# A change to a kernel

A Trainium2 kernel in Tile for eight cores. Each change is traced through the code before it is run; then its result is given, and at the end why.

## The inputs

From the reference program:

~~~python
D_MODEL = 2048
BATCH = 1
SEQ = 256
DEPTH = 1
ATT_WIDTH = D_MODEL // 2
ATT_HEAD_DIM = 64
ATT_HEADS = ATT_WIDTH // ATT_HEAD_DIM
ATT_KV_HEADS = 4
ATT_KV_WIDTH = ATT_KV_HEADS * ATT_HEAD_DIM
WINDOW = 128
ATT_BLOCK = 128
ML_WIDTH = D_MODEL // 2
ML_HEADS = 4
ML_HEAD_DIM = ML_WIDTH // ML_HEADS
ML_CHUNK = 64
CONV_WIDTH = 4
F_BIAS_LO = 3.0
F_BIAS_HI = 6.0
N_BRANCHES = 2
PEER_HEADS = 8
N_KEYS = 128
N_EXPERTS = N_KEYS * N_KEYS
PEER_KEY_DIM = 128
PEER_TOPK_HALF = 16
PEER_TOPK = 16
PEER_TOKEN_BLOCK = 128
EPS = 1e-6
NEG_INF = -1e30
IN_SIZES = (ATT_WIDTH, ATT_KV_WIDTH, ATT_KV_WIDTH,
            ML_WIDTH, ML_WIDTH, ML_WIDTH, ML_WIDTH, ML_HEADS, ML_HEADS,
            N_BRANCHES * D_MODEL)
IN_WIDTH = sum(IN_SIZES)
F_OFFSET = ATT_WIDTH + 2 * ATT_KV_WIDTH + 4 * ML_WIDTH + ML_HEADS
kernel_name = "hybrid_swa_mlstm_peer_block"
_drawn_inputs = setup_float32
def setup_float32(seed: int = 0) -> dict:
    key = jax.random.key(0)
    ks = jax.random.split(key, 20)
    f32 = jnp.float32
    def nrm(k, shape, scale):
        return jax.random.normal(k, shape, f32) * scale
    Dp = DEPTH
    b_in = nrm(ks[3], (Dp, IN_WIDTH), 0.02)
    b_in = b_in.at[:, F_OFFSET:F_OFFSET + ML_HEADS].add(jnp.linspace(F_BIAS_LO, F_BIAS_HI, ML_HEADS))
    return {
        "x": nrm(ks[0], (BATCH, SEQ, D_MODEL), 1.0),
        "norm_mix_g": 1.0 + nrm(ks[1], (Dp, D_MODEL), 0.02),
        "w_in": nrm(ks[2], (Dp, D_MODEL, IN_WIDTH), D_MODEL ** -0.5),
        "b_in": b_in,
        "conv_w": nrm(ks[4], (Dp, CONV_WIDTH, 2 * ML_WIDTH), CONV_WIDTH ** -0.5),
        "conv_b": nrm(ks[5], (Dp, 2 * ML_WIDTH), 0.02),
        "q_norm_g": 1.0 + nrm(ks[6], (Dp, ATT_HEAD_DIM), 0.02),
        "k_norm_g": 1.0 + nrm(ks[7], (Dp, ATT_HEAD_DIM), 0.02),
        "sinks": nrm(ks[8], (Dp, ATT_HEADS), 0.5),
        "ml_norm_g": 1.0 + nrm(ks[9], (Dp, ML_WIDTH), 0.02),
        "w_proj_att": nrm(ks[10], (Dp, ATT_WIDTH, D_MODEL), ATT_WIDTH ** -0.5),
        "w_proj_ml": nrm(ks[11], (Dp, ML_WIDTH, D_MODEL), ML_WIDTH ** -0.5),
        "w_out": nrm(ks[12], (Dp, D_MODEL, D_MODEL), D_MODEL ** -0.5),
        "norm_ffn_g": 1.0 + nrm(ks[13], (Dp, D_MODEL), 0.02),
        "w_peer_q": nrm(ks[14], (Dp, D_MODEL, PEER_HEADS * 2 * PEER_KEY_DIM), D_MODEL ** -0.5),
        "peer_keys": nrm(ks[15], (Dp, PEER_HEADS, 2, N_KEYS, PEER_KEY_DIM), PEER_KEY_DIM ** -0.5),
        "peer_u": nrm(ks[16], (Dp, N_EXPERTS, D_MODEL), D_MODEL ** -0.5),
        "peer_v": nrm(ks[17], (Dp, N_EXPERTS, D_MODEL), PEER_HEADS ** -0.5),
    }
def setup_float32(seed=0):
    import zlib
    import numpy as np
    out = dict(_drawn_inputs(seed))
    spreads = {}
    factors = {'norm_mix_g': 2.693,
     'conv_b': 36.402,
     'q_norm_g': 6.733,
     'k_norm_g': 6.597,
     'sinks': 143.628,
     'ml_norm_g': 15.082,
     'norm_ffn_g': 13.741}
    for name, (base, spread) in spreads.items():
        noise = np.random.default_rng([zlib.crc32(name.encode()), seed]).standard_normal(out[name].shape)
        drawn = base * np.exp(spread * noise) if base else spread * noise
        out[name] = __import__('jax').numpy.asarray(drawn.astype(out[name].dtype))
    for name, factor in factors.items():
        out[name] = (out[name] * factor).astype(out[name].dtype)
    return out
def setup_inputs():
    return {k: jnp.asarray(v).astype(jnp.bfloat16) for k, v in setup_float32(0).items()}
~~~

## The kernel

This version passes the check below. Parts that the changes do not touch are left out, as marked.

~~~python
import numpy as np
# ... lines 2 to 7 stand in the diff
U32 = mybir.dt.uint32
A = mybir.AluOpType
ACT = mybir.ActivationFunctionType
AX = mybir.AxisListType
EIGHT = ("core_a", "core_b", "hbm")
GROUPS = [list(range(8))]
EPS = 1e-6
NEG = -1e30
def input_shard_spec():
    return {
        "sinks": (None, EIGHT),
        "ml_norm_g": (None, EIGHT),
# ... lines 20 to 22 left out
        "norm_ffn_g": (None, EIGHT),
# ... lines 24 to 26 left out
        "peer_v": (None, EIGHT, None),
    }
def kernel(tc: tile.TileContext, ins: dict, outs: list) -> None:
    nc = tc.nc
    V, S, G, T, D = nc.vector, nc.scalar, nc.gpsimd, nc.tensor, nc.sync
    out = outs[0]
    x = ins["x"][0]
    w_in = ins["w_in"][0]
    b_in = ins["b_in"]
    pid = D.partition_id()
    head = pid // 2
    S_pid = S.partition_id()
# ... lines 39 to 50 stand in the diff
        sel_np[c, c // 2] = 1.0
        sel_np[c, 4 + c // 2] = 1.0
        half_np[c, c % 2] = 1.0
    tab_d = nc.inline_tensor(np.concatenate([sel_np, half_np], axis=1), name="core_tab")
    ET = mybir.EngineType
    with (
        tc.sbuf_pool(name="keep", bufs=1) as kp,
        tc.psum_pool(name="pm", bufs=4) as pm,
        tc.psum_pool(name="pt", bufs=2) as pt,
        tc.psum_pool(name="pu", bufs=2) as pu,
    ):
        def sb(shape, dt, name, tag=None):
            return kp.tile(shape, dt, name=name, tag=tag or name)
        def bank(name):
            return pm.tile([128, 512], F32, name=name, tag="bank")
        identb = sb([128, 128], BF, "identb")
        V.memset(identb[:], 1.0)
        G.affine_select(out=identb[:], in_=identb[:], pattern=[[-1, 128]], compare_op=A.is_equal,
                        fill=0.0, base=0, channel_multiplier=1)
        uT = [sb([128, 16, 128], BF, f"uT{e}") for e in range(4)]
        uA = sb([128, 16, 640], BF, "uA")
        uB = sb([128, 16, 896], BF, "uB")
        uT += [uA[:, :, j * 128:(j + 1) * 128] for j in range(5)] + [uB[:, :, j * 128:(j + 1) * 128] for j in range(7)]
        xownT = sb([128, 2, 256], BF, "xownT")
        owner = sb([128, 2], F32, "owner")
        sbc = sb([128, 256], F32, "sbc")
        scol = sb([128, 2], F32, "scol")
        r1 = sb([128, 2], F32, "r1")
# ... lines 79 to 85 stand in the diff
        ysum = sb([128, 8, 4], F16, "ysum")
        early = tc.sbuf_pool(name="early", bufs=1)
        ep = early.__enter__()
        def se(shape, dt, name, tag=None):
            return ep.tile(shape, dt, name=name, tag=tag or name)
        def after(inst, gate):
            if gate is not None:
                tc.add_manual_dep(inst.ins, gate.ins.name,
                                  mybir.DependencyInfo(mybir.DependencyClass.Sync, mybir.DependencyReason.DATA),
                                  reason="paced load")
        def wload(dst, c0, n, q=D, a=0, b=16):
            return q.dma_start(out=dst, in_=w_in[a * 128:b * 128, bass.ds(c0, n)].rearrange("(k p) c -> p k c", p=128))
        def u_load(e, gate=None):
            after(D.dma_start(out=uT[e][:].rearrange("p k f -> p (k f)"),
                              in_=ins["peer_u"][0, e * 128:(e + 1) * 128, :]), gate)
        def u_flip(e, act_only=False, halves=(0, 1)):
            for hf in halves:
                ps = (pu if hf == 0 else pm).tile([128, 8, 128], BF, name="ups", tag="up" if hf == 0 else "bank")
                for k in range(8):
                    g_ = T.transpose(ps[:, k, :], uT[e][:, hf * 8 + k, :], identb[:])
                if hf == 0 and not act_only:
                    V.tensor_copy(uT[e][:, 0:8, :], ps[:])
                else:
                    S.copy(uT[e][:, hf * 8:(hf + 1) * 8, :], ps[:])
            return g_
        ms = tc.manual_schedule(engines={ET.PE, ET.Activation, ET.SP, ET.DVE})
        ms.__enter__()
        xTr = se([128, 16, 256], BF, "xTr", "x_e1")
# ... lines 114 to 120 stand in the diff
        def rows(q, dst, src):
# ... lines 122 to 155 stand in the diff
        hsel = tab[:, 8:10]
        gqk = se([128, 2, 64], BF, "gqk")
        G.dma_start(out=gqk[:, 0, :], in_=ins["q_norm_g"][0:1, :].partition_broadcast(128))
        G.dma_start(out=gqk[:, 1, :], in_=ins["k_norm_g"][0:1, :].partition_broadcast(128))
        G.dma_start(out=brow[0:1, 256:264], in_=b_in[0:1, 5632:5640])
# ... lines 161 to 169 stand in the diff
        epsc = se([128, 1], F32, "epsc")
        V.memset(epsc[:], EPS)
        warm = pu.tile([128, 512], F32, name="warm", tag="up")
        for _ in range(11):
            T.matmul(warm[:], lhsT=inv_d[:, 0:128], rhs=inv_d[:], start=True, stop=True)
        def columns(dst, src, n):
            pps = pt.tile([128, n], BF, name="pps", tag="tp")
            T.transpose(pps[:], src[:], identb[0:n, 0:n])
            V.tensor_copy(dst[:], pps[:])
        gcol = se([128, 16], F32, "gcol")
        pss = bank("pss")
        for a, b, e in ((0, 1, V), (1, 2, S), (2, 5, V), (5, 7, S), (7, 10, V), (10, 12, S), (12, 14, V), (14, 15, S), (15, 16, V)):
            if e is V:
# ... lines 183 to 189 left out
                    T.transpose(gps_[:], grow[:], identb[0:16, 0:16])
        V.tensor_copy(gcol[:], gps_[:])
        rbx = se([128, 256], F32, "rbx")
        S.activation(rbx[:], pss[:, 0:256], ACT.Abs_reciprocal_sqrt, bias=epsc[:])
        xT = se([128, 16, 256], F16, "xT")
        xr = se([128, 9, 256], F32, "xr", "w_e")
        nx = 0
        for k in range(16):
            if k % 2 == 1 or k == 8:
                (G if k in (3, 7, 11, 15) else V).tensor_tensor(out=xr[:, nx, :], in0=xTr[:, k, :], in1=rbx[:], op=A.mult)
                S.activation(xT[:, k, :], xr[:, nx, :], ACT.Copy, scale=gcol[:, k:k + 1])
                nx += 1
# ... lines 202 to 259 stand in the diff
            G.memset(t_[:], 1.0)
            G.affine_select(out=t_[:], in_=t_[:], pattern=[[-1, 128]], compare_op=A.is_equal,
                            fill=0.0, base=0, channel_multiplier=1)
        trih = sb([128, 256], F16, "trih")
        G.memset(trih[:], 1.0)
        G.affine_select(out=trih[:, 0:128], in_=trih[:, 0:128], pattern=[[1, 128]], compare_op=A.is_ge,
                        fill=0.0, base=0, channel_multiplier=-1)
        ntrih = sb([128, 256], F16, "ntrih")
        V.tensor_scalar(out=ntrih[:], in0=trih[:], scalar1=-1.0, scalar2=None, op0=A.mult)
        ninf = sb([128, 1], F32, "ninf")
        G.memset(ninf[:], -3e38)
        mbig = sb([128, 256], F32, "mbig")
        G.memset(mbig[:], 0.0)
        G.affine_select(out=mbig[:, 0:128], in_=mbig[:, 0:128], pattern=[[1, 128]], compare_op=A.is_ge,
                        fill=1e30, base=0, channel_multiplier=-1)
        mattn = sb([128, 2, 256], BF, "mattn")
        G.memset(mattn[:], 0.0)
        for h in range(2):
            G.affine_select(out=mattn[:, h, 0:128], in_=mattn[:, h, 0:128], pattern=[[1, 128]],
                            compare_op=A.is_gt, fill=NEG, base=0, channel_multiplier=-1)
            G.affine_select(out=mattn[:, h, 128:256], in_=mattn[:, h, 128:256], pattern=[[-1, 128]],
                            compare_op=A.is_ge, fill=NEG, base=0, channel_multiplier=1)
        onesh = sb([128, 128], F16, "onesh")
        G.memset(onesh[:], 1.0)
        onesb = sb([128, 128], BF, "onesb")
        G.memset(onesb[:], 1.0)
        onesf = sb([128, 128], F32, "onesf")
        G.memset(onesf[:], 1.0)
        iota2 = sb([128, 128, 2], F16, "iota2")
        G.iota(iota2[:], pattern=[[1, 128], [0, 2]], base=0, channel_multiplier=0,
               allow_small_or_imprecise_dtypes=True)
        iota16 = sb([128, 16], F16, "iota16")
        G.iota(iota16[:], pattern=[[1, 16]], base=0, channel_multiplier=0,
# ... lines 293 to 305 stand in the diff
        rr3 = se([128, 2, 3], F32, "rr3")
        gqs = se([128, 64], F32, "gqs")
        gks = se([128, 64], F32, "gks")
        ift = se([128, 2, 8], F32, "ift")
        snk = se([128, 2], F32, "snk")
        nf = se([128, 2], F32, "nf")
# ... lines 312 to 323 stand in the diff
            else:
                atqs[t] = pu.tile([128, 512], F32, name="atqs", tag="up")
            ps = atps[t] if a > 0 else atqs[t]
            for k in range(16):
                T.matmul(ps[:, a:b], lhsT=xT[:, k, t * 128:(t + 1) * 128], rhs=wat[:, k, a:b], start=k == 0, stop=False)
            T.matmul(ps[:, a:b], lhsT=onesb[:], rhs=brow[:, a:b], start=False, stop=True)
        def att_proj(t):
            att_mm2(t, 128, 264)
            ps = atps[t]
            V.tensor_tensor(out=ift[:, t, :], in0=ps[:, 256:264], in1=sel, op=A.mult)
            V.tensor_reduce(out=iff[:, t, :], in_=ift[:, t, :].rearrange("p (a b) -> p a b", b=4), axis=AX.X, op=A.add)
            V.scalar_tensor_tensor(out=nf[:, t:t + 1], in0=iff[:, t, 1:2], scalar=-1.0, in1=iff[:, t, 1:2], op0=A.mult, op1=A.min)
            V.tensor_scalar(out=mf[:, t:t + 1], in0=iff[:, t, 1:2], scalar1=0.0, scalar2=None, op0=A.min)
        def att_sq(t):
            S.activation(sq3[:, t, 0:128], atqs[t][:, 0:128], ACT.Square, scale=0.125)
        def att_rms(t):
            V.tensor_reduce(out=ss3[:, t, :], in_=sq3[:, t, :].rearrange("p (h d) -> p h d", d=64), axis=AX.X, op=A.add)
            S.activation(rr3[:, t, :], ss3[:, t, :], ACT.Ln, bias=epsc[:])
            S.activation(rr3[:, t, :], rr3[:, t, :], ACT.Exp, scale=-0.5)
        def att_qk(t):
            ps = atps[t]
            for h in range(2):
                V.scalar_tensor_tensor(out=qd[:, t, h * 64:(h + 1) * 64], in0=atqs[t][:, h * 64:(h + 1) * 64],
                                       scalar=rr3[:, t, h:h + 1], in1=gqs[:], op0=A.mult, op1=A.mult)
            V.scalar_tensor_tensor(out=kd[:, t, 0, 0:64], in0=ps[:, 128:192], scalar=rr3[:, t, 2:3], in1=gks[:],
                                   op0=A.mult, op1=A.mult)
            V.tensor_copy(kd[:, t, 1, 64:128], kd[:, t, 0, 0:64])
        lfh = se([128, 2, 2], F16, "lfh")
        ifh = se([128, 2, 2], F16, "ifh")
        def split16(dst, src):
# ... lines 354 to 363 stand in the diff
        S.activation(sq3[:, 0, 128:192], atps[0][:, 128:192], ACT.Square, scale=0.125)
        S.activation(nf[:], nf[:], ACT.Exp)
        S.activation(nf[:], nf[:], ACT.Ln, bias=1.0)
        split16(ifh, iff[:, :, 0])
        V.tensor_scalar(out=gqs[:], in0=gqk[:, 0, :], scalar1=0.125, scalar2=None, op0=A.mult)
        V.tensor_copy(gks[:], gqk[:, 1, :])
        V.tensor_tensor(out=lf[:], in0=mf[:], in1=nf[:], op=A.subtract)
        split16(lfh, lf[:])
        S.copy(va[:, 1, :], atps[1][:, 192:256])
        S.activation(sq3[:, 1, 128:192], atps[1][:, 128:192], ACT.Square, scale=0.125)
        att_mm2(0, 0, 128)
        att_sq(0)
        att_rms(0)
        att_mm2(1, 0, 128)
# ... lines 378 to 390 stand in the diff
        D.dma_start(out=wpa, in_=ins["w_proj_att"][0].rearrange("(k p) c -> p k c", p=128))
        D.dma_start(out=wpm, in_=ins["w_proj_ml"][0].rearrange("(k p) c -> p k c", p=128))
        D.dma_start(out=wq_p[:], in_=ins["w_peer_q"][0].rearrange("(k p) c -> p k c", p=128))
        att_qk(1)
        pF = bank("pF")
        pG = bank("pG")
        def over(col):
            return col.to_broadcast([128, 128])
        def decay_sum(ps, tri, last):
            for p in range(2):
                T.matmul(ps[:, 0:256], lhsT=over(lfh[:, p, 0:1]), rhs=tri[:], start=p == 0, stop=False)
# ... lines 402 to 417 left out
        V.tensor_tensor_scan(out=cb[:], data0=pF[:, 0:256], data1=ninf[:].to_broadcast([128, 256]), initial=-3e38, op0=A.max, op1=A.max)
        acol = se([128, 2], F32, "acol")
        atmp = se([128, 2, 128], F32, "atmp")
        for t in range(2):
            V.scalar_tensor_tensor(out=atmp[:, t, :], in0=pF[:, t * 128:128 + t * 128], scalar=1.0, in1=identf[:],
                                   op0=A.mult, op1=A.mult, accum_out=acol[:, t:t + 1])
        Dm = se([128, 384], F32, "Dm")
        V.scalar_tensor_tensor(out=Dm[:, 0:256], in0=cb[:], scalar=acol[:, 0:1], in1=mbig[:], op0=A.subtract, op1=A.max)
        V.scalar_tensor_tensor(out=Dm[:, 256:384], in0=cb[:, 128:256], scalar=acol[:, 1:2], in1=mbig[:, 0:128],
                               op0=A.subtract, op1=A.max)
        S.activation(Dm[:], Dm[:], ACT.Exp, scale=-1.0)
        for t in range(2):
# ... lines 430 to 443 stand in the diff
        gps = {}
        def gate_mm(j, a=0, b=16):
            w = wg0 if j < 2 else wg1
            if a == 0:
                gps[j] = bank("gps") if j == 2 else pu.tile([128, 512], F32, name="gps", tag="up")
            for k in range(a, b):
                g_ = T.matmul(gps[j][:, 0:256], lhsT=w[:, k, (j % 2) * 128:(j % 2 + 1) * 128], rhs=xT[:, k, :], start=k == 0, stop=k == 15)
            return g_
        pn = [se([128, 2, 256], F16, f"pn{t}") for t in range(2)]
        scp, mxs, ess, pes, zs = {}, {}, {}, {}, {}
        def att_mm(t):
            nk = 128 if t == 0 else 256
            mo = 128 if t == 0 else 0
            ps = scp[t] = bank("sps")
            for h in range(2):
                o_ = ps[:, h * nk:(h + 1) * nk]
                T.matmul(o_, lhsT=identb[:], rhs=mattn[:, h, mo:256], start=True, stop=False)
                T.matmul(o_, lhsT=qT[:, t * 128:(t + 1) * 128],
                         rhs=kT[:, h, 0:nk], start=False, stop=True)
        def att_max(t):
# ... lines 464 to 470 left out
            V.tensor_tensor(out=es[:], in0=snk[:], in1=mx[:], op=A.add)
        def att_exp(t):
# ... lines 473 to 476 left out
            for h in range(2):
                S.activation(pe_[:, h, 0:nk], ps[:, h * nk:(h + 1) * nk], ACT.Exp, bias=mx[:, h:h + 1], accum_out=z[:, h:h + 1])
            S.activation(es[:], es[:], ACT.Exp)
        def att_norm(t):
            nk = 128 if t == 0 else 256
            z = zs[t]
            V.tensor_tensor(out=z[:], in0=z[:], in1=ess[t][:], op=A.add)
# ... lines 484 to 494 left out
            return pT
        def att_av(t, pT):
            nkt = 1 + t
            for h in range(2):
                for j in range(nkt):
                    T.matmul(pav[h * 64:(h + 1) * 64, t * 128:(t + 1) * 128], lhsT=va[:, j, :], rhs=pT[:, h * nkt + j, :],
                             start=j == 0, stop=j == nkt - 1)
        att_mm(1)
        V.tensor_copy(snk[:], snk_b[:])
        att_max(1)
        att_mm(0)
# ... lines 506 to 513 stand in the diff
        def o_mm(a, b):
            for k in range(a, b):
                T.matmul(pO[:, 0:256], lhsT=wo[:, k, :], rhs=xT[:, k, :], start=k == 0, stop=k == 15)
        o_mm(0, 5)
        att_max(0)
        pD = bank("pD")
        T.matmul(pD[:, 0:256], lhsT=onesh[:], rhs=Sc[:, 0:256], start=True, stop=False)
        T.matmul(pD[:, 128:256], lhsT=onesh[:], rhs=Sc[:, 256:384], start=False, stop=True)
        T.matmul(pD[:, 256:512], lhsT=onesb[:], rhs=sqn[:, 0:256], start=True, stop=False)
        T.matmul(pD[:, 256:512], lhsT=onesb[:], rhs=sqn[:, 256:512], start=False, stop=True)
        o_mm(5, 16)
        hn = se([128, 256], F32, "hn")
        hn2 = se([128, 256], F32, "hn2")
        dd = se([128, 256], F32, "dd")
        R = se([128, 256], F32, "R")
        so = se([128, 256], F32, "so")
        send1 = se([128, 2, 256], F16, "send1")
        V.tensor_scalar(out=hn[:], in0=pN[:, 0:256], scalar1=hsel[:, 0:1], scalar2=None, op0=A.mult)
# ... lines 532 to 535 left out
        V.tensor_tensor(out=dd[:], in0=dd[:], in1=em[:], op=A.max)
        V.scalar_tensor_tensor(out=dd[:], in0=dd[:], scalar=EPS, in1=dd[:], op0=A.mult, op1=A.mult)
        V.scalar_tensor_tensor(out=R[:], in0=pD[:, 256:512], scalar=1.0 / 256.0, in1=dd[:], op0=A.mult, op1=A.add)
        V.tensor_scalar(out=R[:], in0=R[:], scalar1=1e-18, scalar2=1e18, op0=A.max, op1=A.min)
        S.activation(R[:], R[:], ACT.Ln)
        V.tensor_scalar(out=so[:], in0=pO[:, 0:256], scalar1=lcol[:, 0:1], scalar2=-40.0, op0=A.add, op1=A.max)
        S.activation(so[:], so[:], ACT.Exp, scale=-1.0)
        S.activation(so[:], so[:], ACT.Ln, bias=1.0)
# ... lines 544 to 549 left out
        V.scalar_tensor_tensor(out=hn2[:], in0=pN[:, 256:512], scalar=hsel[:, 1:2], in1=hn[:], op0=A.mult, op1=A.add)
        V.scalar_tensor_tensor(out=R[:], in0=R[:], scalar=0.5, in1=so[:], op0=A.mult, op1=A.add)
        S.activation(R[:], R[:], ACT.Exp, scale=-1.0)
        pav = bank("pav")
        att_av(1, pT1)
        att_av(0, pT0)
        S.copy(send1[:, 0, :], pav[:, 0:256])
        V.scalar_tensor_tensor(out=send1[:, 1, :], in0=hn2[:], scalar=lcol[:, 5:6], in1=R[:], op0=A.mult, op1=A.mult)
        with nc.allow_low_precision(reason="a sum with one nonzero term"):
            V.tensor_reduce(out=fold[:], in_=identb[:].rearrange("p (r q) -> p q r", r=8), axis=AX.X, op=A.add)
        V.tensor_scalar(out=owner[:], in0=hsel, scalar1=tab[:, 3:4], scalar2=None, op0=A.mult)
        gbh = se([128, 4], F32, "gbh")
        V.tensor_scalar(out=gbh[:], in0=lcol[:, 1:5], scalar1=0.5, scalar2=None, op0=A.mult)
# ... lines 563 to 567 left out
        V.tensor_scalar(out=sd[:], in0=r1[:], scalar1=1.0, scalar2=None, op0=A.add)
        V.reciprocal(sd[:], sd[:])
        V.tensor_tensor(out=scol[:], in0=sd[:], in1=r1[:], op=A.mult)
        V.tensor_scalar(out=sbc[:], in0=rbx[:], scalar1=1.0, scalar2=None, op0=A.add)
        V.reciprocal(sbc[:], sbc[:])
        V.tensor_tensor(out=sbc[:], in0=sbc[:], in1=rbx[:], op=A.mult)
        e1 = se([128, 8, 2, 256], F16, "e1", "x_e1")
        with tc.collective(replica_groups=GROUPS, shared_outs=[e1[:]], sems=1) as cc:
            n = cc.remote_dma_broadcast_einops(e1[:], send1[:], remote_sem=cc.sems[0], repeat="R p a f -> S p R a f")
            cc.wait_inc(cc.sems[0], n, acquire=[e1[:]])
            sent = cc.last_trigger
        gate = gate_mm(1, 5, 16)
        after(D.dma_start(out=wou[:], in_=ins["w_out"][0].rearrange("(k p) c -> p k c", p=128)), gate)
        S.preload_act_table_set("gelu_and_others")
        def gate_tanh(j, src):
            S.activation(gt[:, j, :], src, ACT.Tanh, bias=gbh[:, j:j + 1], scale=0.5)
# ... lines 584 to 592 left out
        def merge(m):
            c_ = slice(m * 256, (m + 1) * 256)
            pA = bank("pA")
            pM = bank("pM")
            for k in range(8):
                T.matmul(pA[:, 0:256], lhsT=wpa[:, k, m * 128:(m + 1) * 128], rhs=e1[:, k, 0, :], start=k == 0, stop=k == 7)
            V.scalar_tensor_tensor(out=mg1[:, c_], in0=gt[:, m, :], scalar=1.0, in1=pA[:, 0:256], op0=A.add, op1=A.mult)
            for k in range(8):
                g_ = T.matmul(pM[:, 0:256], lhsT=wpm[:, k, m * 128:(m + 1) * 128], rhs=e1[:, k, 1, :], start=k == 0, stop=k == 7)
                if m == 0 and k == 0:
                    u_load(1, g_)
            V.scalar_tensor_tensor(out=mg2[:, c_], in0=gt[:, 2 + m, :], scalar=1.0, in1=pM[:, 0:256], op0=A.add, op1=A.mult)
            V.tensor_tensor(out=send2[:, m, :], in0=mg1[:, c_], in1=mg2[:, c_], op=A.add)
        e2 = se([128, 2, 8, 256], F16, "e2", "x_e2")
        with tc.collective(replica_groups=GROUPS, shared_outs=[e2[:]], sems=2) as cc:
            for m in range(2):
                merge(m)
                ns[m] = cc.remote_dma_broadcast_einops(e2[:, m], send2[:, m, :], remote_sem=cc.sems[m], repeat="R p f -> S p R f")
            sent = cc.last_trigger
            for m in range(2):
                cc.wait_inc(cc.sems[m], ns[m], acquire=[e2[:, m]])
# ... lines 614 to 617 left out
        S.copy(xownT[:].rearrange("p m (t q) -> p (m t) q", t=2), pxo[:])
        u_flip(0)
        gate = u_flip(1)
        u_load(2, gate)
        u_load(3)
        keys = se([128, 2, 128], BF, "keys")
        D.dma_start(out=keys[:], in_=ins["peer_keys"][0, 0].rearrange("c n k -> n c k"))
        pO2 = [bank(f"pO2{m}") for m in range(2)]
        zt = se([128, 2, 256], F32, "zt", "t2_2")
# ... lines 627 to 633 left out
        for m in range(2):
            V.scalar_tensor_tensor(out=x2[:, m, :], in0=pO2[m][:, 0:256], scalar=0.5, in1=xownT[:, m, :], op0=A.mult, op1=A.add)
# ... lines 636 to 640 left out
        pq = bank("pq")
# ... lines 642 to 646 left out
        S.copy(keysT[:], pkT[:])
        with tc.collective(replica_groups=GROUPS, shared_outs=[yall[:], ysum[:]], sems=3) as cc:
            for m in range(2):
                ns[m] = cc.remote_dma_broadcast_einops(yall[:, m], send3[:, m * 256:(m + 1) * 256], remote_sem=cc.sems[m],
# ... lines 651 to 657 left out
            ns[2] = cc.remote_dma_broadcast_einops(ysum[:], send3[:, 512:516], remote_sem=cc.sems[2], repeat="R p f -> S p R f")
            sent = cc.last_trigger
            for m in range(2):
                cc.wait_inc(cc.sems[m], ns[m], acquire=[yall[:, m]])
            cc.wait_inc(cc.sems[2], ns[2], acquire=[ysum[:]])
        D.dma_start_transpose(out=uA[:], in_=ins["peer_u"][0, 512:1152, :])
        D.dma_start_transpose(out=uB[:], in_=ins["peer_u"][0, 1152:2048, :])
        early.__exit__(None, None, None)
        late = tc.sbuf_pool(name="late", bufs=1)
        lp = late.__enter__()
# ... lines 668 to 670 left out
        def v_load(n, gate=None):
            q, b = n // 4, n % 4
            after(D.dma_start(out=vt[:, 4 * b:4 * b + 4, q * 512:(q + 1) * 512],
                              in_=ins["peer_v"][0, b * 512:(b + 1) * 512, q * 512:(q + 1) * 512].rearrange("(i p) f -> p i f", p=128)), gate)
# ... lines 675 to 678 left out
        V.tensor_reduce(out=ss4[:], in_=ysum[:].rearrange("p r t -> p t r"), axis=AX.X, op=A.add)
        V.tensor_tensor(out=ss2[:], in0=ss4[:, 0:2], in1=ss4[:, 2:4], op=A.add)
        V.scalar_tensor_tensor(out=se2[:], in0=scol[:], scalar=EPS, in1=scol[:], op0=A.mult, op1=A.mult)
        V.scalar_tensor_tensor(out=ss2[:], in0=ss2[:], scalar=1.0 / 8.0, in1=se2[:], op0=A.mult, op1=A.add)
        G.tensor_tensor(out=r2[:], in0=ss2[:], in1=phalf[:, 0:2], op=A.pow)
        r2h = sl([128, 2], F32, "r2h")
        V.tensor_scalar(out=r2h[:], in0=r2[:], scalar1=0.5, scalar2=None, op0=A.mult)
        rdg = sl([128, 2, 128], F16, "rdg")
        prb = bank("prb")
# ... lines 688 to 690 left out
        gate = None
        pqp = [bank("pqp") for c in range(2)]
# ... lines 693 to 700 left out
        for c in range(2):
            S.copy(qpT[:, c, :], pqp[c][:, 0:256])
# ... lines 703 to 709 left out
        def scores():
            psc = bank("psc")
# ... lines 712 to 715 left out
            for t in range(2):
                S.copy(sc[:, 2 * t:2 * t + 2, :].rearrange("p a n -> p (a n)"), psc[:, t * 256:(t + 1) * 256])
# ... lines 718 to 734 left out
        def topk():
# ... lines 736 to 741 left out
            for t in range(2):
                V.tensor_tensor(out=cand[:, t, :].rearrange("p (a b) -> p a b", b=16),
                                in0=tv[:, 2 * t, :].unsqueeze(2).to_broadcast([128, 16, 16]),
                                in1=tv[:, 2 * t + 1, :].unsqueeze(1).to_broadcast([128, 16, 16]), op=A.add)
# ... lines 746 to 752 left out
            for t in range(2):
                S.activation(ge[:, t, :], cv[:, t, :], ACT.Tanh, bias=nmx[:, t:t + 1], scale=r2h[:, t:t + 1])
# ... lines 755 to 764 left out
            V.tensor_scalar(out=gd[:], in0=ge[:], scalar1=-1.0, scalar2=1.0, op0=A.mult, op1=A.add)
# ... lines 766 to 769 left out
            for t in range(2):
                V.scalar_tensor_tensor(out=ge[:, t, :], in0=ge[:, t, :], scalar=1.0, in1=gd[:, t, :], op0=A.add, op1=A.mult,
                                       accum_out=zg[:, t:t + 1])
            with nc.allow_low_precision(reason="a sum with one nonzero integer below 128"):
                for t in range(2):
                    V.tensor_reduce(out=pk[:, t, 0:2, :], in_=eq[:, 2 * t:2 * t + 2], axis=AX.X, op=A.add)
# ... lines 776 to 781 left out
        Wt = sb([128, 8, 16, 32], F16, "Wt", "y_WA")
        Ws = sl([128, 8, 16, 32], F16, "Ws")
        WA = [None, None]
        def route():
# ... lines 786 to 791 left out
            with tc.collective(replica_groups=GROUPS, shared_outs=[ijg[:]], sems=1) as cc:
                n = cc.remote_dma_broadcast_einops(ijg[:].rearrange("p c f -> p (c f)"), send4[:].rearrange("p s c f -> p s (c f)"),
                                                   remote_sem=cc.sems[0], rearrange="R p S f -> S (R p) f")
                cc.wait_inc(cc.sems[0], n, acquire=[ijg[:]])
                return cc.last_trigger
        Am = sb([128, 16, 128, 2], F16, "Am", "wq_Am")
# ... lines 798 to 805 left out
        def w_mm(q):
# ... lines 807 to 810 left out
            (V.tensor_copy if q == 7 else S.copy)(Ws[:, :, :, q * 4:q * 4 + 4].rearrange("p s i t -> p t (s i)"), pw[:])
        x2t = sl([128, 2, 256], F32, "x2t")
        x2r = []
        def x2_rows():
# ... lines 815 to 820 left out
            S.copy(x2t[:].rearrange("p t f -> p (t f)"), px[:].rearrange("p t m f -> p (t m f)"))
            for t in range(2):
                dst = x2r[t][:].rearrange("p (r f) -> p r f", r=8)
                with tc.collective(replica_groups=GROUPS, shared_outs=[dst], sems=1) as cc:
                    n = cc.remote_dma_broadcast_einops(dst, x2t[:, t, :], remote_sem=cc.sems[0], rearrange="R (S p) f -> S p R f")
                    cc.wait_inc(cc.sems[0], n, acquire=[dst])
        def w_send():
            with tc.collective(replica_groups=GROUPS, shared_outs=[Wt[:]], sems=1) as cc:
                n = cc.remote_dma_broadcast_einops(Wt[:].rearrange("p s i t -> p s (i t)"), Ws[:].rearrange("p s i t -> p s (i t)"),
                                                   remote_sem=cc.sems[0], rearrange="R p S f -> S p R f")
                cc.wait_inc(cc.sems[0], n, acquire=[Wt[:]])
                return cc.last_trigger
        def mix(t, a, b):
            if a == 0:
                WA[t] = sb([128, 16, 128], F16, f"WA{t}", f"uT{2 + t}")
# ... lines 836 to 841 left out
        for i in range(16):
            ps = bank("aps")
            gate = None
            for k in range(16):
                g_ = T.matmul(ps[:, 0:256], lhsT=uT[i][:, 2 * (k % 8) + k // 8, :], rhs=xs[:, k // 8, k % 8, :],
                              start=k == 0, stop=k == 15)
                gate = gate or g_
# ... lines 849 to 859 left out
            for r in range(V_AT.get(i, 0)):
                v_load(nv, gate if nv else sent)
                nv += 1
            S.activation(act[:, i, :], ps[:, 0:256], ACT.Gelu)
            if i == W_AT[-1][0] + 1:
                for n in range(nv, 16):
                    v_load(n, gate)
        mix(0, 0, 12)
        oR = [sb([128, 2048], BF, f"oR{t}", f"uT{t}") for t in range(2)]
        ends = sb([128, 4, 2048], BF, "ends", "uA")
        oTs = sb([128, 2, 2048], BF, "oTs", "uB")
# ... lines 871 to 873 left out
        def down(t, q, mid={}):
            ps = bank("ops")
# ... lines 876 to 879 left out
            (S.copy if q % 2 else V.tensor_copy)(oT[t][:, q * 512:(q + 1) * 512], ps[:])
        def scatter(cc, j, t, a, b):
            return cc.remote_dma_broadcast_einops(oR[t][:, a:b], oT[t][:, a:b], remote_sem=cc.sems[j],
                                                  rearrange="R (S p) f -> S (R p) f")
        def gather(cc, j, t, a, b):
            return cc.remote_dma_broadcast_einops(fall[t][:, a:b], fin[t][:, a:b], remote_sem=cc.sems[j],
                                                  repeat="R p f -> S (R p) f")
        def store(t, a, b):
            D.dma_start(out=out[0, t * 128:(t + 1) * 128, a:b], in_=fall[t][:, a:b])
        def chunk(t, c):
            return lambda: reduce_rows(t, c * 512, c * 512 + 512)
        def reduce_rows(t, a, b):
            for c in range(a, b, 512):
# ... lines 893 to 895 left out
                V.tensor_tensor(out=fin[t][:, c:e], in0=ps[0:16, 0:e - c], in1=x2r[t][:, c:e], op=A.add)
# ... lines 897 to 903 left out
        with tc.collective(replica_groups=GROUPS, shared_outs=[oR[0][:]], sems=1) as cc:
            n = scatter(cc, 0, 0, 0, 2048)
            cc.wait_inc(cc.sems[0], n, acquire=[oR[0][:]])
        down(1, 0, {10: chunk(0, 0), 14: chunk(0, 1)})
        down(1, 1, {2: chunk(0, 2), 6: chunk(0, 3)})
        with tc.collective(replica_groups=GROUPS, shared_outs=[fall[0], oR[1][:, 0:1024]], sems=2) as cc:
            n = gather(cc, 0, 0, 0, 2048)
            n2 = scatter(cc, 1, 1, 0, 1024)
            cc.wait_inc(cc.sems[0], n, acquire=[fall[0]])
            store(0, 0, 2048)
            cc.wait_inc(cc.sems[1], n2, acquire=[oR[1][:, 0:1024]])
        down(1, 2, {11: chunk(1, 0), 15: chunk(1, 1)})
        BLOCKS = ((1664, 256), (1920, 128))
        part = [sb([128, 8, n], BF, f"part{j}", ("wq_Am", "y_WA")[j]) for j, (c, n) in enumerate(BLOCKS)]
        def down_block(c, n, direct, mid={}):
            ps = bank("obs")
# ... lines 920 to 923 left out
            if not direct:
                S.copy(oT[1][:, c:c + n], ps[:, 0:n])
                return
            for a in range(c, c + n, 128):
                j, m = divmod(a - 1536, 256)
                V.scalar_tensor_tensor(out=oT[1][:, a:a + 128], in0=x2t[:, 1, m:m + 128], scalar=owner[:, j:j + 1],
                                       in1=ps[:, a - c:a - c + 128], op0=A.mult, op1=A.add)
        def gather_block(cc, j):
            c, n = BLOCKS[j]
            return cc.remote_dma_broadcast_einops(part[j][:], oT[1][:, c:c + n], remote_sem=cc.sems[j + 2], repeat="R p f -> S p R f")
        def sum_block(j):
# ... lines 935 to 938 left out
            (V.tensor_copy if j else S.copy)(fall[1][:, c:c + n], ps[:, 0:n])
            store(1, c, c + n)
        down_block(1536, 128, False)
        with tc.collective(replica_groups=GROUPS, shared_outs=[fall[1][:], oR[1][:, 1024:1664], part[0][:], part[1][:]], sems=5) as cc:
# ... lines 943 to 946 left out
            cc.wait_inc(cc.sems[0], nA, acquire=[fall[1][:, 0:1024]])
            store(1, 0, 1024)
            cc.wait_inc(cc.sems[1], nB, acquire=[oR[1][:, 1024:1664]])
# ... lines 950 to 953 left out
            cc.wait_inc(cc.sems[2], n0, acquire=[part[0][:]])
            sum_block(0)
            cc.wait_inc(cc.sems[3], n1, acquire=[part[1][:]])
            sum_block(1)
            cc.wait_inc(cc.sems[4], nC, acquire=[fall[1][:, 1024:1664]])
            store(1, 1024, 1664)
        ms.__exit__(None, None, None)
        late.__exit__(None, None, None)
~~~

## The check

Each version is built for the chip and then run in the instruction-level simulator with its race detector on. The run must end, and the outputs must be finite and agree with the reference within bounds. A version can fail by a data race, a semaphore race, a deadlock, NaN or inf, wrong values, a read of memory that it has not written, or a refusal by the build. The simulator fills memory that was never written with NaN and refuses most reads of bytes that still belong to an earlier tile. Tile gives a tile its slot at its first write; tiles of one tag take their slots in the order in which the code first writes them, while other ready work may be reordered; a deadlock over slots is found when the kernel is built.

## Change 1, to the kernel above

~~~diff
--- before.py
+++ after.py
@@ -2,6 +2,8 @@
 import concourse.bass as bass
 import concourse.tile as tile
 from concourse import mybir
+from concourse.libnrt import get_dma_mask_from_physical
+from concourse.replica_groups import get_cc_xor_peer_info
 F32 = mybir.dt.float32
 F16 = mybir.dt.float16
 BF = mybir.dt.bfloat16
@@ -39,12 +41,7 @@
     S_head = S_pid // 2
     G_pid = G.partition_id()
     G_head = G_pid // 2
-    G_pid = G.partition_id()
-    G_head = G_pid // 2
-    G_pid = G.partition_id()
-    G_head = G_pid // 2
-    G_pid = G.partition_id()
-    G_head = G_pid // 2
+    D_qk, S_qk, G_qk = (p % 2 * 1024 + p // 2 * 256 for p in (pid, S_pid, G_pid))
     sel_np = np.zeros((8, 8), np.float32)
     half_np = np.zeros((8, 2), np.float32)
     for c in range(8):
@@ -79,7 +76,7 @@
         x2 = sb([128, 2, 256], F32, "x2")
         fold = sb([128, 16], BF, "fold")
         keysT = sb([128, 2, 128], BF, "keysT")
-        pcol = sb([128, 24], F32, "pcol")
+        pcol = sb([128, 12], F32, "pcol")
         lcol = sb([128, 8], F32, "lcol")
         wq_p = sb([128, 16, 256], BF, "wq_p", "wq_Am")
         yall = sb([128, 2, 8, 256], F16, "yall", "y_WA")
@@ -114,7 +111,7 @@
         for a, b in ((0, 12), (12, 16)):
             D.dma_start_transpose(out=xTr[:, a:b, :], in_=x[:, a * 128:b * 128])
         S.preload_act_table_set("abs_reciprocal_sqrt_and_small")
-        prow = se([24, 128], BF, "prow")
+        prow = se([12, 128], BF, "prow")
         grow = se([16, 128], BF, "grow")
         lrow = se([8, 128], BF, "lrow")
         cw = ins["conv_w"][0]
@@ -122,34 +119,18 @@
             q.dma_start(out=dst, in_=src.rearrange("(k p) -> k p", p=128))
         rows(S, grow[:], ins["norm_mix_g"][0])
         for m in range(2):
-            S.dma_start(out=prow[8 + m * 4:12 + m * 4, :], in_=cw[:, bass.ds(1024 + m * 128 + S_head * 256, 128)])
-        rows(S, prow[22:24, :], b_in[0, bass.ds(2560 + S_head * 256, 256)])
-        wmk = se([128, 16, 256], BF, "wmk", "w_a")
-        wload(wmk[:, 0:8, :], 2560 + S_head * 256, 256, S, 0, 8)
-        rows(S, prow[20:22, :], b_in[0, bass.ds(1536 + S_head * 256, 256)])
+            S.dma_start(out=prow[m * 4:4 + m * 4, :], in_=cw[:, bass.ds(m * 128 + S_qk, 128)])
+        rows(S, prow[10:12, :], b_in[0, bass.ds(1536 + S_qk, 256)])
+        wqk = se([128, 16, 256], BF, "wqk", "w_a")
+        wload(wqk[:, 0:8, :], 1536 + S_qk, 256, S, 0, 8)
         wat = se([128, 16, 264], BF, "wat", "w_d")
-        wload(wmk[:, 8:16, :], 2560 + head * 256, 256, D, 8, 16)
-        wmq = se([128, 16, 256], BF, "wmq", "w_b")
-        wmv = se([128, 16, 256], BF, "wmv", "w_c")
+        wload(wqk[:, 8:16, :], 1536 + D_qk, 256, D, 8, 16)
+        wmv = se([128, 16, 128], BF, "wmv")
         wo = se([128, 16, 128], BF, "wo")
-        wload(wmq[:], 1536 + head * 256, 256)
-        brow = se([128, 520], BF, "brow")
+        wload(wmv[:], 3584 + pid * 128, 128)
+        brow = se([128, 392], BF, "brow")
         V.memset(brow[:], 0.0)
-        wload(wat[:, :, 128:192], 1024 + head * 64, 64)
-        wload(wat[:, :, 192:256], 1280 + head * 64, 64)
-        wload(wat[:, :, 256:264], 5632, 8)
-        wload(wat[:, :, 0:128], pid * 128, 128)
-        wload(wmv[:], 3584 + head * 256, 256)
-        wload(wo[:], 4608 + pid * 128, 128)
-        rows(D, lrow[0:1, :], b_in[0, bass.ds(4608 + pid * 128, 128)])
-        rows(D, lrow[1:3, :], b_in[0, bass.ds(5640 + pid * 256, 256)])
-        rows(D, lrow[3:5, :], b_in[0, bass.ds(7688 + pid * 256, 256)])
-        rows(D, lrow[5:6, :], ins["ml_norm_g"][0])
-        rows(D, lrow[6:8, :], ins["norm_ffn_g"][0])
-        for m in range(2):
-            G.dma_start(out=prow[m * 4:4 + m * 4, :], in_=cw[:, bass.ds(m * 128 + G_head * 256, 128)])
-        for j, base in ((0, 0), (1, 1024)):
-            rows(G, prow[16 + 2 * j:18 + 2 * j, :], ins["conv_b"][0, bass.ds(base + G_head * 256, 256)])
+        rows(G, prow[8:10, :], ins["conv_b"][0, bass.ds(G_qk, 256)])
         tab = se([128, 10], F32, "tab")
         G.dma_start(out=tab[:], in_=tab_d[bass.ds(G_pid, 1), :].partition_broadcast(128))
         sel = tab[:, 0:8]
@@ -161,9 +142,14 @@
         G.dma_start(out=brow[0:1, 0:128], in_=b_in[0:1, bass.ds(G_pid * 128, 128)])
         G.dma_start(out=brow[0:1, 128:256].rearrange("o (j c) -> o j c", j=2),
                     in_=b_in[0:1, 1024:1536].rearrange("o (j c) -> o j c", j=2)[:, :, bass.ds(G_head * 64, 64)])
-        G.dma_start(out=brow[0:1, 264:520], in_=b_in[0:1, bass.ds(3584 + G_head * 256, 256)])
+        G.dma_start(out=brow[0:1, 264:392], in_=b_in[0:1, bass.ds(3584 + G_pid * 128, 128)])
         snk_b = se([128, 2], BF, "snk_b")
         G.dma_start(out=snk_b[:], in_=ins["sinks"][0:1, :].partition_broadcast(128))
+        mine = se([128, 768], F16, "mine")
+        both = se([128, 2, 768], F16, "both")
+        pair = tc.collective(replica_groups=GROUPS, shared_outs=[both[:]], sems=2)
+        pcc = pair.__enter__()
+        passed = pcc.remote_sem_update_broadcast(pcc.sems[1]).ins.remote_sem_inc()
         xsq = se([128, 16, 256], BF, "xsq", "x_e2")
         inv_d = se([128, 512], BF, "inv_d")
         V.memset(inv_d[:], 1.0 / 2048.0)
@@ -202,58 +188,52 @@
             else:
                 V.scalar_tensor_tensor(out=xT[:, k, :], in0=xTr[:, k, :], scalar=gcol[:, k:k + 1], in1=rbx[:], op0=A.mult, op1=A.mult)
         S.preload_act_table_set("silu_and_others")
-        xpre = se([128, 4, 260], F16, "xpre", "t2_2")
+        xpre = se([128, 2, 260], F16, "xpre", "t2_2")
         V.memset(xpre[:, :, 0:3], 0.0)
-        qkT = se([128, 4, 256], F16, "qkT")
-        qkps = {}
-        def qk_proj(m):
-            qk_mm(m)
-            qk_ev(m)
-        def qk_mm(m):
-            w = wmq if m < 2 else wmk
-            ps = qkps[m] = bank("qkps")
-            for k in range(16):
-                T.matmul(ps[:, 0:256], lhsT=w[:, k, (m % 2) * 128:(m % 2 + 1) * 128], rhs=xT[:, k, :],
-                         start=k == 0, stop=k == 15)
-        def qk_ev(m):
-            S.activation(xpre[:, m, 3:259], qkps[m][:, 0:256], ACT.Identity, bias=pcol[:, 20 + m:21 + m])
-        cacc = [se([128, 256], F32, f"cacc{m}") for m in range(4)]
-        def qk_tap(m, i):
-            acc = cacc[m]
-            c0 = (m // 2) * 8 + (m % 2) * 4
-            if i == 0:
-                S.activation(acc[:], xpre[:, m, 0:256], ACT.Copy, scale=pcol[:, c0:c0 + 1])
-            else:
-                V.scalar_tensor_tensor(out=acc[:], in0=xpre[:, m, i:i + 256], scalar=pcol[:, c0 + i:c0 + i + 1], in1=acc[:],
-                                       op0=A.mult, op1=A.add)
-        def qk_silu(m, src=None):
-            S.activation(qkT[:, m, :], src if src is not None else cacc[m][:], ACT.Silu, bias=pcol[:, 16 + m:17 + m])
         diag = se([128, 4, 128], BF, "diag")
-        for m in (2, 3):
-            qkps[m] = bank("qkps")
+        ones1 = se([128, 128], BF, "ones1")
+        V.memset(ones1[:], 1.0)
+        cacc = se([128, 256], F32, "cacc")
+        qkps = [bank("qkps") for m in range(2)]
+        first = None
         for k in range(16):
-            for m in (2, 3):
-                T.matmul(qkps[m][:, 0:256], lhsT=wmk[:, k, (m - 2) * 128:(m - 1) * 128], rhs=xT[:, k, :], start=k == 0, stop=k == 15)
+            for m in range(2):
+                g_ = T.matmul(qkps[m][:, 0:256], lhsT=wqk[:, k, m * 128:(m + 1) * 128], rhs=xT[:, k, :], start=k == 0, stop=k == 15)
+                first = first or g_
             if k == 10:
-                columns(pcol, prow, 24)
-        for m in (2, 3):
-            qk_ev(m)
-            qk_tap(m, 0)
-        qk_mm(0)
-        qk_ev(0)
-        qk_tap(0, 0)
+                columns(pcol, prow, 12)
+        after(wload(wat[:, :, 256:264], 5632, 8), first)
+        wload(wat[:, :, 128:192], 1024 + head * 64, 64)
+        wload(wat[:, :, 192:256], 1280 + head * 64, 64)
+        wload(wat[:, 0:8, 0:128], pid * 128, 128, D, 0, 8)
         for i in range(4):
             V.tensor_scalar(out=diag[:, i, :], in0=identb[:], scalar1=pcol[:, 4 + i:5 + i], scalar2=None, op0=A.mult)
+        for m in range(2):
+            S.activation(xpre[:, m, 3:259], qkps[m][:, 0:256], ACT.Identity, bias=pcol[:, 10 + m:11 + m])
+        S.activation(cacc[:], xpre[:, 0, 0:256], ACT.Copy, scale=pcol[:, 0:1])
         for i in range(1, 4):
-            qk_tap(2, i)
-            qk_tap(3, i)
-        qk_mm(1)
-        qk_ev(1)
-        qk_silu(2)
-        qk_silu(3)
-        for i in range(1, 4):
-            qk_tap(0, i)
-        qk_silu(0)
+            V.scalar_tensor_tensor(out=cacc[:], in0=xpre[:, 0, i:i + 256], scalar=pcol[:, i:i + 1], in1=cacc[:],
+                                   op0=A.mult, op1=A.add)
+        mvps = bank("mvps")
+        for t in range(2):
+            o_ = mvps[:, t * 128:(t + 1) * 128]
+            for k in range(16):
+                T.matmul(o_, lhsT=xT[:, k, t * 128:(t + 1) * 128], rhs=wmv[:, k, :], start=k == 0, stop=False)
+            T.matmul(o_, lhsT=ones1[:], rhs=brow[:, 264:392], start=False, stop=True)
+            if t == 0:
+                pc = bank("cvps")
+                for i in range(4):
+                    T.matmul(pc[:, 0:256], lhsT=diag[:, i, :], rhs=xpre[:, 1, i:i + 256], start=i == 0, stop=i == 3)
+        S.activation(mine[:, 256:512], pc[:, 0:256], ACT.Silu, bias=pcol[:, 9:10])
+        S.activation(mine[:, 0:256], cacc[:], ACT.Silu, bias=pcol[:, 8:9])
+        gate = S.copy(mine[:, 512:768], mvps[:, 0:256])
+        after(wload(wat[:, 8:16, 0:128], pid * 128, 128, D, 8, 16), gate)
+        wload(wo[:], 4608 + pid * 128, 128)
+        rows(D, lrow[0:1, :], b_in[0, bass.ds(4608 + pid * 128, 128)])
+        rows(D, lrow[1:3, :], b_in[0, bass.ds(5640 + pid * 256, 256)])
+        rows(D, lrow[3:5, :], b_in[0, bass.ds(7688 + pid * 256, 256)])
+        rows(D, lrow[5:6, :], ins["ml_norm_g"][0])
+        rows(D, lrow[6:8, :], ins["norm_ffn_g"][0])
         identh = sb([128, 128], F16, "identh")
         identf = sb([128, 128], F32, "identf")
         for t_ in (identh, identf):
@@ -293,13 +273,25 @@
                allow_small_or_imprecise_dtypes=True)
         phalf = sb([128, 8], F32, "phalf")
         G.memset(phalf[:], -0.5)
-        wg0 = se([128, 16, 256], BF, "wg0", "w_a")
-        wg1 = se([128, 16, 256], BF, "wg1", "w_b")
+        got = 0
+        for arm in tc.SwitchCoreId([ET.Pool]):
+            h = arm.logical % 2
+            me = arm.pa.phys
+            got = 0
+            peer = get_cc_xor_peer_info(arm.logical, 1, node_id_4=arm.node_id_4)
+            for p, r, mask in ((peer.peer_pid, peer.peer_routing_id, peer.peer_dma_mask),
+                               (arm.pa.pnc, arm.pa.rid, get_dma_mask_from_physical(me, me))):
+                pcc.remote_dma(both[:, h, :], mine[:], remote_sem=pcc.sems[0], pid=p, routing_id=r, dma_engine_mask=mask)
+                got += mask.bit_count()
+        pcc.wait_inc(pcc.sems[0], got, acquire=[both[:]])
+        pcc.wait_inc(pcc.sems[1], passed, acquire=[both[:]])
+        pair.__exit__(None, None, None)
+        wg0 = se([128, 16, 256], BF, "wg0", "w_b")
+        wg1 = se([128, 16, 256], BF, "wg1", "w_e")
         qd = se([128, 2, 128], F16, "qd")
         kd = se([128, 2, 2, 128], F16, "kd")
         G.memset(kd[:], 0.0)
         va = se([128, 2, 64], F16, "va")
-        vm = se([128, 2, 256], F16, "vm")
         iff = se([128, 2, 2], F32, "iff")
         sq3 = se([128, 2, 192], F32, "sq3")
         ss3 = se([128, 2, 3], F32, "ss3")
@@ -312,12 +304,6 @@
         lf = se([128, 2], F32, "lf")
         mf = se([128, 2], F32, "mf")
         atps, atqs = {}, {}
-        def mv_proj(t):
-            ps = bank("mvps")
-            for k in range(16):
-                T.matmul(ps[:, 0:256], lhsT=xT[:, k, t * 128:(t + 1) * 128], rhs=wmv[:, k, :], start=k == 0, stop=False)
-            T.matmul(ps[:, 0:256], lhsT=onesb[:], rhs=brow[:, 264:520], start=False, stop=True)
-            S.copy(vm[:, t, :], ps[:, 0:256])
         def att_mm2(t, a, b):
             if a > 0:
                 atps[t] = bank("atps")
@@ -354,10 +340,6 @@
             V.tensor_copy(dst[:, 0, :], src)
             V.tensor_tensor(out=dst[:, 1, :], in0=src, in1=dst[:, 0, :], op=A.subtract)
         att_proj(0)
-        pc = bank("cvps")
-        for i in range(4):
-            T.matmul(pc[:, 0:256], lhsT=diag[:, i, :], rhs=xpre[:, 1, i:i + 256], start=i == 0, stop=i == 3)
-        qk_silu(1, pc[:, 0:256])
         S.preload_act_table_set("natural_log_exp_and_others")
         att_proj(1)
         S.copy(va[:, 0, :], atps[0][:, 192:256])
@@ -378,13 +360,12 @@
         att_sq(1)
         att_qk(0)
         att_rms(1)
-        mv_proj(0)
         wload(wg0[:], 5640 + pid * 256, 256)
         wload(wg1[:], 7688 + pid * 256, 256)
         u_load(0)
         xown = se([128, 2, 256], BF, "xown")
         D.dma_start(out=xown[:], in_=x[:, bass.ds(pid * 256, 256)].rearrange("(t p) c -> p t c", p=128))
-        wpam = se([128, 16, 256], BF, "wpam", "w_c")
+        wpam = se([128, 16, 256], BF, "wpam", "w_a")
         wpa = wpam[:, 0:8, :]
         wpm = wpam[:, 8:16, :]
         wou = se([128, 16, 256], BF, "wou", "w_d")
@@ -430,14 +411,13 @@
             V.tensor_copy(qT[:, t * 128:(t + 1) * 128], qkts[t][:, 0, :])
             V.tensor_copy(kT[:, :, t * 128:(t + 1) * 128], qkts[t][:, 1:3, :])
         pS = bank("pS")
-        for j in range(2):
-            T.matmul(pS[:, 0:256], lhsT=qkT[:, 2 + j, 0:128], rhs=qkT[:, j, :], start=j == 0, stop=j == 1)
-        for j in range(2):
-            T.matmul(pS[:, 256:384], lhsT=qkT[:, 2 + j, 128:256], rhs=qkT[:, j, 128:256], start=j == 0, stop=j == 1)
+        for j in range(0, 512, 256):
+            T.matmul(pS[:, 0:256], lhsT=both[:, 1, j:j + 128], rhs=both[:, 0, j:j + 256], start=j == 0, stop=j == 256)
+        for j in range(0, 512, 256):
+            T.matmul(pS[:, 256:384], lhsT=both[:, 1, j + 128:j + 256], rhs=both[:, 0, j + 128:j + 256], start=j == 0, stop=j == 256)
         em = se([128, 256], F32, "em")
         V.tensor_tensor(out=em[:], in0=pG[:, 0:256], in1=cb[:], op=A.add)
         S.activation(em[:], em[:], ACT.Exp, scale=-1.0)
-        mv_proj(1)
         Sc = se([128, 384], F16, "Sc")
         V.scalar_tensor_tensor(out=Sc[:], in0=pS[:, 0:384], scalar=1.0 / 16.0, in1=Dm[:], op0=A.mult, op1=A.mult)
         gt = se([128, 4, 256], F16, "gt")
@@ -506,8 +486,8 @@
         columns(lcol, lrow, 8)
         pN = bank("pN")
         for h in range(2):
-            T.matmul(pN[:, h * 256:(h + 1) * 256], lhsT=vm[:, 0, h * 128:(h + 1) * 128], rhs=Sc[:, 0:256], start=True, stop=False)
-            T.matmul(pN[:, h * 256 + 128:(h + 1) * 256], lhsT=vm[:, 1, h * 128:(h + 1) * 128], rhs=Sc[:, 256:384], start=False, stop=True)
+            T.matmul(pN[:, h * 256:(h + 1) * 256], lhsT=both[:, h, 512:640], rhs=Sc[:, 0:256], start=True, stop=False)
+            T.matmul(pN[:, h * 256 + 128:(h + 1) * 256], lhsT=both[:, h, 640:768], rhs=Sc[:, 256:384], start=False, stop=True)
         sqn = se([128, 512], BF, "sqn")
         S.activation(sqn[:], pN[:], ACT.Square)
         pO = pu.tile([128, 512], F32, name="pO", tag="up")
~~~

### Trace

1. The diff, in order.
   - Imports: two library helpers for DMA masks and the xor peer.
   - Duplicate `G_pid` lines go. `D_qk, S_qk, G_qk` appear, from `p % 2 * 1024 + p // 2 * 256`.
   - `pcol` becomes [128,12] and `prow` [12,128].
   - Loads: `wqk` (tag `w_a`) replaces `wmk` and `wmq`. `wmv` is [128,16,128] under its own tag. `brow` is 392 wide. The `wat`, `wo` and `lrow` loads move later.
   - `mine`, `both` and a collective `pair` with two semaphores are added, with an early broadcast on `sems[1]`.
   - Projection and convolution: two channel blocks instead of four, `ones1` added, `mvps` moved here, and three writes into `mine`.
   - Exchange: `SwitchCoreId([ET.Pool])` sends `mine` to the peer and to the core itself, followed by two waits.
   - Tags: `wg0` stays on `w_b`, `wg1` moves from `w_b`'s old neighbourhood to `w_e`, and `wpam` moves to `w_a`. `vm`, `mv_proj`, `qkT` and the old tail of the convolution go.
   - `pS` and `pN` read `both`.

2. Columns by core. The input widths put q at 1024+256+256 = 1536, k at 2560, v at 3584 and o at 4608. Core 0 has offset 0, so it loads 1536..1791, which is q of head 0. Core 1 has 1024, so it loads 2560..2815, k of head 0. Core 4 has 512, q of head 2. Core 7 has 1024+768 = 1792, so it loads 3328..3583, the last k head. `conv_w` and `conv_b` have 2048 channels, and core 7 ends at 1792+256 = 2048, in bounds. The v slice `3584 + pid * 128` is head `pid // 2`, half `pid % 2`. Even cores therefore produce q and odd cores k, each with half of v.

3. Parameter rows. Does every row of `prow` get written, and does each index match? Rows 0–3 and 4–7 come from `prow[m * 4:4 + m * 4, :]`, rows 8–9 from `conv_b`, rows 10–11 from `b_in`. All twelve are written before `columns(pcol, prow, 12)`. The readers are `pcol[:, 10 + m:11 + m]` (input bias), `pcol[:, i:i + 1]` (taps of block 0), `pcol[:, 4 + i:5 + i]` (taps of block 1 in `diag`) and columns 8 and 9 as the Silu bias. All agree.

4. Early constants. `onesb` is made later, so the v bias matmul needs another source: `V.memset(ones1[:], 1.0)` precedes it. `brow` is zeroed whole. Row 0, columns 264..391, is then loaded from `3584 + G_pid * 128`, and is read by `brow[:, 264:392]` in `mvps`. Attention still reads 0..263. The ones matmul over a row 0 that alone is nonzero adds the bias once.

5. PSUM. Can `mvps` lose data between its two column groups? The t=0 group of columns 0..127 runs k=0..15 and the bias with `stop=True`, before the t=1 group starts. The second start clears bits over the bank, and the Trainium skill's PSUM page says it clears bits, not data. The first group is finished, so its values stay. The convolution sits in its own bank, `pc`, with start at i=0 and stop at i=3.

6. Bank slots. First writes under `bank` run `qkps[0]`, `qkps[1]`, `mvps`, `cvps`, with `pss` before. Four buffers hold the four. `pss` is released by the `rbx` activation, which precedes the xT that the `qkps` and `mvps` projections read. `atps[0]` next needs `qkps[0]`, released by the `ACT.Identity` evacuation, which is issued before any reader of `mine`. No wait points backwards.

7. Engine order around the block. PE: the projections, the transpose of `prow` at k=10, `mvps` t=0, the four `diag` matmuls, `mvps` t=1. DVE: the `pcol` copy, four `diag` products, three taps. ACT: two Identity, one Copy, then Silu of `pc`, Silu of `cacc`, and the copy of `mvps`. PE's `diag` matmuls need ACT's second Identity and the DVE products, both depending only on earlier PE work. There is no cycle.

8. SP gating. `after(wload(wat[:, :, 256:264], 5632, 8), first)` waits for the first q/k matmul. That matmul needs `wqk`, whose second half precedes it on SP and whose first half is on the ACT queue. The second gate is the `mvps` copy. It needs `wmv`, loaded on SP before either gate, and `brow`, loaded on the Pool queue. `wat` is covered: rows 0..7 and 8..15 of columns 0..127 by two loads, the rest by three. `lrow` rows 0..7 all load before `columns(lcol, lrow, 8)`.

9. Tags. `wpam` reuses `w_a` after the q/k matmuls of PE. `wg1` reuses `w_e` after `xr`, whose last readers are the xT activations. `xr` takes 9·256·4 = 9216 bytes and `wg1` 16·256·2 = 8192. In the printed lines, `w_b` now has only `wg0`, and `w_c` is gone. The pool loses more than it gains: `w_c` 8192, `qkT` 2048, three `cacc` tiles 3072 and `vm` 1024, against `wmv` 4096, `mine` 1536, `both` 3072 and `ones1` 256.

10. Exchange contents. Core h of a pair writes `both[:, h, :]` on both itself and its xor-1 peer. After both arrive, slot 0 holds q and v half 0, slot 1 k and v half 1. `mine` is written in 0:256, 256:512 and 512:768, so all 768 columns are defined before the send reads them. The source is in SBUF, legal for a DMA.

11. Exchange counts. Each arm resets `got`, adds the peer mask's bits and its own mask's bits. A core receives one transfer from its peer and one from itself, so the wait is right if mask sizes agree across cores. Could the last arm's `got` be wrong for another core? That needs masks of different size. The helpers' bodies are not printed, and the Trainium skill does not say. Nothing printed makes them differ.

12. The `sems[1]` wait. Every core broadcasts once, and every core waits for `passed`, taken from the broadcast instruction itself. The semaphores differ, so data increments cannot meet the `sems[1]` wait. The broadcast precedes the Pool switch and depends on no result, so no circle of cores arises. `both` has a tag of its own, so an early peer write overlays no earlier printed tile.

13. Transposes. The broadcast can fall near the initial `xTr` transposes, and the Trainium skill's page on hangs warns of transposes beside remote writes, semaphore-only ones included. Tile serializes transposes against remote-DMA sends; whether that covers a bare semaphore update is not printed. This stays open but points at no certain failure.

14. Consumers. `pS` uses k `both[:, 1, j:j + 128]` with q `both[:, 0, j:j + 256]`, j = 0 and 256: two channel blocks, start at 0, stop at 256. The second piece uses times 128..255 of both. `pN` takes `both[:, h, 512:640]` for t=0 and `640:768` for t=1, the old `vm` slices. The F16 type is unchanged. The reads follow the waits through `acquire=[both[:]]`.

15. Weighing. Indices, slots, orders and space all close. The riskiest access is the peer's write into `both`; `pcc.wait_inc(pcc.sems[0], got, acquire=[both[:]])` closes it, subject to the mask counts. The remaining risk is the collective's unseen rules, where a mismatch would most likely show as a hang or a semaphore race. The forecast is a pass.

Verdict before the run: it passes the check (chance of passing: 70 in 100).

### Result

The version passed the check.

## Why change 1 passed

A near version failed with a semaphore race:

~~~text
concourse.bass_interp.WorkerRaceCondition: Worker process crashed during simulation: 1 (exit code 1), 6 (exit code 1)
Worker 1 raised bass_rust.SemaphoreRace: core 2 (I-1771) increments semaphore 255:monotonic_255 from 16 to 18 and is ordered neither after Pool (I-413)'s wait for it >= 16 nor after core 0 (I-174) (incremented it to 2), core 5 (I-174) (incremented it to 4), core 7 (I-174) (incremented it to 6), core 3 (I-174) (incremented it to 8), core 4 (I-174) (incremented it to 10), core 2 (I-174) (incremented it to 12), core 1 (I-174) (incremented it to 14), core 6 (I-174) (incremented it to 16), which that wait counted: on hardware it may land first and be what that wait saw instead.
[cut]
~~~

From that version to this one:

~~~diff
--- before.py
+++ after.py
@@ -148,6 +148,7 @@
         mine = se([128, 768], F16, "mine")
         both = se([128, 2, 768], F16, "both")
-        pair = tc.collective(replica_groups=GROUPS, shared_outs=[both[:]], sems=1)
+        pair = tc.collective(replica_groups=GROUPS, shared_outs=[both[:]], sems=2)
         pcc = pair.__enter__()
+        passed = pcc.remote_sem_update_broadcast(pcc.sems[1]).ins.remote_sem_inc()
         xsq = se([128, 16, 256], BF, "xsq", "x_e2")
         inv_d = se([128, 512], BF, "inv_d")
@@ -284,4 +285,5 @@
                 got += mask.bit_count()
         pcc.wait_inc(pcc.sems[0], got, acquire=[both[:]])
+        pcc.wait_inc(pcc.sems[1], passed, acquire=[both[:]])
         pair.__exit__(None, None, None)
         wg0 = se([128, 16, 256], BF, "wg0", "w_b")
~~~

The place that could most easily break is a later increment of a semaphore that all eight cores raise, with only a pair exchange to order it. The pair exchange only joins a core with its xor-1 peer, so its data count on `sems[0]` says nothing about the other six cores.

In the near version the collective had `sems=1`, and its code sent no signal to all cores on a second semaphore. The message shows the result: core 2 (I-1771) increments semaphore 255 from 16 to 18, ordered neither after Pool (I-413)'s wait for 16 nor after the eight increments (I-174) which that wait counted. A core can run on past the pair exchange while a core outside its pair has not yet passed its own wait for 16, and the first core's later increment may stand in there for a missing one. Which statements those ids are is not printed. I-174 on every core adds 2, the amount a push to all cores adds, so it is likely an all-core signal that the collective sends by itself. It is not the exchange's count on `sems[0]`, which only the two cores of a pair raise.

The passing version sends `pcc.remote_sem_update_broadcast(pcc.sems[1])` from every core and declares `pcc.wait_inc(pcc.sems[1], passed, acquire=[both[:]])`. `wait_inc` itself executes nothing; the readers of `both`, first the `pS` matmuls, wait for all eight cores. What depends on those reads, `send1` and its broadcast included, is thereby ordered after every core's signal. These lines are all that differs between the two versions, and with them the race is gone.

The trace in hindsight. The forecast was right. Step 12 came nearest: it saw separate semaphores and no circle of cores, but not what the `sems[1]` wait is for, namely that a pair exchange orders only two cores. Step 1 is false in "`wg0` stays on `w_b`" : the diff moves it from `w_a` to `w_b`, and `wg1` from `w_b` to `w_e`. Step 11 rested on unprinted helper bodies and step 13 on an unprinted rule; the pass settles that the counts matched in the simulator, and leaves the transpose doubt about the chip open. Step 9's totals were partial.

To carry over. When an exchange between all cores is preceded or replaced by one between pairs, check that each core's later increments of a shared remote semaphore are still ordered after the earlier wait on it, or after every increment which that wait counted, not only its peer's.
